# A change to a kernel

A Trainium2 kernel in raw Bass. Each change is traced through the code before it is run; then its result is given, and at the end why.

## The inputs

From the reference program:

~~~python
D_MODEL = 1024
BATCH = 1
SEQ = 256
DEPTH = 2
HEAD_DIM = 64
NSA_HEADS = 8
NSA_GROUPS = 2
CMP_BLOCK = 32
CMP_STRIDE = 16
CMP_HIDDEN = 256
SEL_BLOCK = 64
SEL_TOPK = 8
NSA_WINDOW = 512
SWA_HEADS = 8
SWA_GROUPS = 2
SWA_WINDOW = 128
FOX_HEADS = 8
FOX_GATE_BIAS = 3.0
Q_BLOCK = 128
REL_BUCKETS = 32
REL_MAX_DIST = 128
D_FF = 2816
N_BRANCH = 3
LN_EPS = 1e-5
DN_ALPHA = (2 * DEPTH) ** 0.25
DN_BETA = (8 * DEPTH) ** -0.25
W_A = NSA_HEADS * HEAD_DIM
KV_A = NSA_GROUPS * HEAD_DIM
W_B = SWA_HEADS * HEAD_DIM
KV_B = SWA_GROUPS * HEAD_DIM
W_C = FOX_HEADS * HEAD_DIM
D_IN = W_A + 6 * KV_A + 3 * NSA_HEADS + W_B + 2 * KV_B + 3 * W_C + FOX_HEADS
N_MIXERS = 2
SSD_D_INNER = 2 * D_MODEL
SSD_HEAD_DIM = 64
SSD_N_HEADS = SSD_D_INNER // SSD_HEAD_DIM
SSD_N_GROUPS = 4
SSD_HEADS_PER_GROUP = SSD_N_HEADS // SSD_N_GROUPS
SSD_D_STATE = 128
SSD_D_CONV = 4
SSD_CHUNK = 128
SSD_CONV_DIM = SSD_D_INNER + 2 * SSD_N_GROUPS * SSD_D_STATE
ATT_HEAD_DIM = 64
ROPE_THETA = 500000.0
def setup_inputs(seed=0):
    out = dict(first_inputs(seed))
    for name, value in second_inputs(seed + 1).items():
        if name != "x":
            out[name + "_2"] = value
    return out
def setup_inputs(seed=0):
    import zlib
    import numpy as np
    out = dict(_drawn_inputs(seed))
    spreads = {}
    factors = {'cmp_pe_k': 28.302,
     'cmp_pe_v': 5.167,
     'swa_sinks': 7.675,
     'fox_b_f': 39.64,
     'b_gate': 51.826,
     'ssd_conv_b_2': 3.151,
     'ssd_d_2': 30.103,
     'ssd_norm_w_2': 5.033,
     'moe_b_router_group_2': 18.366,
     'moe_b_router_expert_2': 6.492}
    for name, (base, spread) in spreads.items():
        noise = np.random.default_rng([zlib.crc32(name.encode()), seed]).standard_normal(out[name].shape)
        drawn = base * np.exp(spread * noise) if base else spread * noise
        out[name] = jnp.asarray(drawn.astype(out[name].dtype))
    for name, factor in factors.items():
        out[name] = (out[name] * factor).astype(out[name].dtype)
    return out
~~~

## The kernel

This version passes the check below. Parts that the changes do not touch are left out, as marked.

~~~python
from contextlib import ExitStack
import numpy as np
import concourse.bass as bass
from concourse import mybir
F32 = mybir.dt.float32
F32R = mybir.dt.float32r
I32 = mybir.dt.int32
ALU = mybir.AluOpType
ACT = mybir.ActivationFunctionType
AX = mybir.AxisListType.X
P = 128
D = 1024
S = 256
KT = D // P
TT = S // P
DEPTH = 2
HD = 64
SCALE = HD ** -0.5
NEG = -1e30
D_FF = 2816
CHUNK = 256
EXPERTS = 32
HIDDEN = 512
ALPHA = (2 * DEPTH) ** 0.25
LN_EPS = 1e-5
NC_CMP = 15
RING = 12
SLOT = 2048
AHEAD = RING - 2
# ... lines 30 to 35 stand in the diff
SLOTS = 64
class Signal:
    def __init__(self, sem, credit=0):
        self.sem = sem
        self.base = credit
        self.issued = credit
    def one(self):
        self.issued += 1
        return 1
    def at(self, n):
        return self.base + n
class Chain:
    def __init__(self, sem):
        self.sem = sem
        self.n = 0
    def link(self, eng, ins):
        self.n += 1
        ins.then_inc(self.sem, 1)
        eng.wait_ge(self.sem, self.n)
class WeightStream:
# ... lines 56 to 62 left out
        self.issued = RING
# ... lines 64 to 76 left out
    def issue(self, sp, upto):
        for pos in range(self.issued, min(upto, len(self.loads))):
# ... lines 79 to 81 left out
            for into, src in self.loads[pos]:
                sp.dma_start(into(self.slot(pos)), src).then_inc(self.landed[pos % RING], 16)
        self.issued = max(self.issued, upto)
# ... lines 85 to 118 left out
class Core:
    def __init__(self, nc, ctx, a, out):
# ... lines 121 to 125 left out
        def sb(name, shape):
            return ctx.enter_context(nc.sbuf_tensor(name, shape, F32))
        self.ring = sb("ring", [P, RING, SLOT])
        self.x = sb("x_rows", [P, TT, D])
        self.xT = sb("xT", [P, KT, S])
        self.norm = sb("norm_params", [P, 2, D])
        self.E = sb("bias_tiles", [P, 17 * 384])
        self.ident = sb("ident", [P, P])
        self.ones = sb("ones", [P, P])
# ... lines 135 to 140 stand in the diff
        self.scratch = nc.dram_tensor("bias_scratch", [16, 512], F32, kind="Internal").ap()
        self.slots_dram = nc.dram_tensor("slots_scratch", [DEPTH, EXPERTS, S], F32, kind="Internal").ap()
        self.over = ctx.enter_context(nc.sbuf_tensor("slots_overrun", [1, 1], I32))
        self.lent = 0
        self.open_arena()
        ctx.callback(self.close_arena)
        self.gates_dram = nc.dram_tensor("gates_scratch", [DEPTH, EXPERTS, S], F32, kind="Internal").ap()
        self.small = self.counted("small_loads_landed")
# ... lines 149 to 151 left out
        self.norm_loaded = self.counted("norm_params_landed")
        self.hid_full = self.counted("hidden_products_full")
        self.sg_full = self.counted("silu_full")
# ... lines 155 to 160 stand in the diff
        self.w_split = self.counted("weight_parts_ready")
        self.units_done = self.counted("weight_unit_products_done", credit=UNITS)
        self.h_hi = self.counted("hidden_upper_part_ready")
        self.x_new = self.counted("x_rows_ready")
        self.xT_ps = self.counted("xT_in_psum")
# ... lines 166 to 177 left out
        self.mix = self.counted("mixer_rows_ready")
# ... lines 179 to 187 left out
        self.dve_chain = Chain(ctx.enter_context(nc.semaphore("vector_chain")))
        self.act_chain = Chain(ctx.enter_context(nc.semaphore("scalar_chain")))
        self.dense = [DenseCounts(self, l) for l in range(DEPTH)]
        self.packed = [PackedCounts(self, l) for l in range(DEPTH)]
        landed = [ctx.enter_context(nc.semaphore(f"weights_landed_{n}")) for n in range(RING)]
        used = ctx.enter_context(nc.semaphore("weights_used"))
# ... lines 194 to 200 stand in the diff
        self.lent += 1
    def counted(self, name, credit=0):
        s = Signal(self.ctx.enter_context(self.nc.semaphore(name)), credit)
        self.counts.append(s)
        return s
    def next_stage(self):
        for s in self.counts:
            s.base = s.issued
# ... lines 209 to 215 stand in the diff
        self.etaken += n
        assert self.etaken <= 17 * 384
        return v
def window(view, offset, dims):
    return bass.AP(view.tensor, view.offset + offset, [view.ap[0]] + dims)
def setup_stage(c):
    nc, a, ps = c.nc, c.a, c.ps
    c.taken = 0
# ... lines 224 to 228 left out
    s = c.stream
    with nc.Block() as block:
        @block.sync
# ... lines 232 to 237 stand in the diff
            sp.dma_start(E_v[:, 16, :], a["c_causal"]).then_inc(c.small.sem, 16)
            sp.dma_start(c.tri[:, :, :], a["c_tri"]).then_inc(c.small.sem, 16)
            sp.dma_start(c.tiny[:, 0:2], a["c_cols"]).then_inc(c.small.sem, 16)
            s.issue(sp, RING + AHEAD)
        @block.scalar
        def _(act):
            act.wait_ge(c.setup_dve.sem, 2)
# ... lines 245 to 251 stand in the diff
                    m = pe.transpose(ps[:, 2 * t + k // 4, (k % 4) * P:(k % 4 + 1) * P],
                                     c.x[:, t, k * P:(k + 1) * P], c.ident[:, :])
            m.then_inc(c.setup_pe.sem, 1)
        @block.vector
        def _(dve):
            dve.memset(c.ones[:, :], 1.0)
            dve.memset(c.zeros[:, :], 0.0)
            dve.memset(c.tiny[:, 2:3], 0.0).then_inc(s.used, RING)
            dve.memset(c.tiny[:, 3:4], 0.0).then_inc(c.h_full.sem, 4)
            dve.memset(c.tiny[:, 8:9], 0.0).then_inc(c.units_done.sem, UNITS)
            dve.memset(c.tiny[:, 4:8], 0.0).then_inc(c.setup_dve.sem, 1)
            dve.wait_ge(c.setup_pe.sem, 1)
            dve.tensor_tensor(brow[0:16, :], ps[0:16, 7, :], bmask[0:16, :], ALU.add).then_inc(c.setup_dve.sem, 1)
            dve.wait_ge(c.setup_pe.sem, 2)
            for t in range(TT):
# ... lines 267 to 273 stand in the diff
    def __init__(self, c, chunks, source):
        self.chunks = chunks
        self.source = source
        self.loops = chunks // BODY
        self.tail = chunks % BODY
        self.pad = c.stream.align()
        self.pos = len(c.stream.loads)
        for n in range(3 * chunks):
            c.stream.add(source(n % RING, n // RING))
def issue_mlp(s, sp, mlp):
    p0 = mlp.pos
    s.issue(sp, p0 + RING)
    if mlp.loops > 1:
        with sp.Fori(1, mlp.loops) as i:
            for q in range(RING):
                sp.wait_ge(s.used, i * RING + (p0 + q - RING + 1))
                into, src = mlp.source(q, i)
                sp.dma_start(into(s.slot(q)), src).then_inc(s.landed[q], 16)
    s.issued = max(s.issued, p0 + RING * mlp.loops)
# ... lines 293 to 297 left out
def flip_bias_stage(c):
    c.taken = 0
# ... lines 300 to 302 left out
    with c.nc.Block() as block:
        @block.sync
        def _(sp):
            sp.dma_start(flip, c.a["c_flip"]).then_inc(c.small.sem, 16)
        @block.tensor
        def _(pe):
            pe.wait_ge(c.bias_landed.sem, 16)
            pe.wait_ge(c.small.sem, c.small.at(16))
            for h in range(N_TILES):
                if h >= 8:
                    sig = (c.aux_dve, c.aux_act)[h % 2]
                    pe.wait_ge(sig.sem, sig.at(h // 2 - 3))
                pe.matmul(c.ps[:, h % 8, 0:384], flip, E_v[:, h, :], start=True, stop=True).then_inc(c.aux_pe.sem, c.aux_pe.one())
        @block.vector
        def _(dve):
            for h in range(0, N_TILES, 2):
                dve.wait_ge(c.aux_pe.sem, c.aux_pe.at(h + 1))
                dve.tensor_copy(E_v[:, h, :], c.ps[:, h % 8, 0:384]).then_inc(c.aux_dve.sem, c.aux_dve.one())
        @block.scalar
        def _(act):
            for h in range(1, N_TILES, 2):
                act.wait_ge(c.aux_pe.sem, c.aux_pe.at(h + 1))
                act.activation(E_v[:, h, :], c.ps[:, h % 8, 0:384], ACT.Copy).then_inc(c.aux_act.sem, c.aux_act.one())
    c.small.issued += 16
    c.next_stage()
def mlp_stage(c, mlp, load_norm, load_first=None):
    c.close_arena()
    with ExitStack() as scope:
        def sb(name, shape, dtype=F32R):
            return scope.enter_context(c.nc.sbuf_tensor(f"{name}_{c.lent}", shape, dtype))
        w_parts = [[sb(f"weight_{part}_{b}", [P, UNIT]) for part in ("upper", "lower")] for b in range(UNITS)]
        x_parts = [sb(f"x_{part}", [P, KT, S]) for part in ("upper", "lower")]
        h_parts = [sb(f"hidden_{part}", [P, 2, S]) for part in ("upper", "lower")]
        hid = [sb(f"hidden_{b}", [P, S], F32) for b in range(2)]
        sg = [sb(f"silu_{b}", [P, S], F32) for b in range(2)]
        mlp_programs(c, mlp, load_norm, load_first, w_parts, x_parts, h_parts, hid, sg)
    c.open_arena()
# ... lines 340 to 345 stand in the diff
    def units(n):
        order = ((0, 0), (1, 0), (0, 1), (1, 1), (2, 0), (2, 1))
# ... lines 348 to 351 left out
    def part(b, which, slot):
        v = w_parts[b][which][:, :]
# ... lines 354 to 361 left out
    with nc.Block() as block:
        @block.sync
        def _(sp):
            if load_first:
                load_first(c, sp)
            issue_mlp(s, sp, mlp)
        @block.tensor
        def _(pe):
# ... lines 370 to 373 left out
            def chunk(i, n):
                for u, (slot, half, b) in enumerate(units(n)):
                    pe.wait_ge(c.w_split.sem, i * 6 * BODY + c.w_split.at(6 * n + u + 1))
                    w = [part(b, which, slot) for which in range(2)]
                    if u < 4:
# ... lines 379 to 381 left out
                        for k in range(KT):
                            for of_w, of_x in PARTS:
                                mm = pe.matmul(ps[:, 4 + m % 4, u % 2 * S:(u % 2 + 1) * S], w[of_w][:, k, :],
                                               x_parts[of_x][:, k, :], start=(k == 0 and (of_w, of_x) == PARTS[0]),
                                               stop=(k == KT - 1 and (of_w, of_x) == PARTS[-1]))
# ... lines 387 to 393 left out
                    mm.then_inc(c.units_done.sem, 1)
            pe.wait_ge(c.x_split.sem, c.x_split.at(4))
# ... lines 396 to 404 stand in the diff
                        act.wait_ge(s.landed[slot], i * 16 + slots0[slot])
                    act.wait_ge(c.units_done.sem, i * 6 * BODY + c.units_done.at(6 * n + u - UNITS + 1))
                    act.activation(part(b, 0, slot), source(slot, half), ACT.Copy).then_inc(c.w_hi.sem, 1)
# ... lines 408 to 411 left out
                    act.activation(sg[m % 2][:, :], ps[:, 4 + m % 4, 0:S], ACT.Silu).then_inc(c.sg_full.sem, 1)
            for part_k in range(4):
# ... lines 414 to 419 stand in the diff
                for u, (slot, half, b) in enumerate(units(n)):
                    dve.wait_ge(c.w_hi.sem, i * 6 * BODY + c.w_hi.at(6 * n + u + 1))
                    dve.tensor_tensor(part(b, 1, slot), source(slot, half), part(b, 0, slot).bitcast(F32),
                                      ALU.subtract).then_inc(c.w_split.sem, 1)
                for j in range(2):
# ... lines 425 to 432 left out
                    dve.tensor_tensor(h_parts[1][:, j, :], hid[m % 2][:, :], h_parts[0][:, j, :].bitcast(F32),
                                      ALU.subtract).then_inc(c.h_full.sem, 1)
            for part_k in range(4):
                k = slice(2 * part_k, 2 * part_k + 2)
                dve.wait_ge(c.x_hi.sem, c.x_hi.at(part_k + 1))
                dve.tensor_tensor(x_parts[1][:, k, :], c.xT[:, k, :], x_parts[0][:, k, :].bitcast(F32),
                                  ALU.subtract).then_inc(c.x_split.sem, 1)
            bodies(dve, chunk)
    for sig in (c.sg_full, c.h_full, c.h_hi):
        sig.issued += 2 * mlp.chunks
    for sig in (c.w_hi, c.w_split, c.units_done):
        sig.issued += 6 * mlp.chunks
    c.x_hi.issued += 4
    c.x_split.issued += 4
    c.next_stage()
def norm_loader(c, gamma, beta):
    def load(act):
        act.dma_start(c.norm[:, 0, :], gamma.partition_broadcast(P)).then_inc(c.norm_loaded.sem, 16)
        act.dma_start(c.norm[:, 1, :], beta.partition_broadcast(P)).then_inc(c.norm_loaded.sem, 16)
# ... lines 452 to 500 stand in the diff
                for t in range(TT):
                    pe.wait_ge(c.x_new.sem, c.x_new.at(t + 1))
# ... lines 503 to 512 stand in the diff
        self.copy = copy
        self.engine = engine
        self.needs = needs
        self.frees = frees
def run_projections(c, groups, pe=None, act=None, dve=None, banks=(4, 5, 6, 7), owed=0):
    s = c.stream
# ... lines 519 to 547 left out
def settle(c, pe, owed):
    if owed:
        pe.drain().then_inc(c.stream.used, owed)
# ... lines 551 to 556 left out
def feature_tiles(c, pos, cols, dst, engine, frees=0):
# ... lines 558 to 561 left out
    def __init__(self, q, k, nk, bias, values, extra=None, sink=None):
# ... lines 563 to 565 left out
        self.bias = bias
# ... lines 567 to 569 left out
def attention_stage(c, units, raw, nm, lsum, before=None):
    nc, ps, s = c.nc, c.ps, c.stream
    n = len(units)
    norm = c.norm[:, :, :].rearrange("p k n -> p (k n)")
# ... lines 574 to 582 left out
    with nc.Block() as block:
        @block.tensor
        def _(pe):
            for step in range(n + 3):
# ... lines 587 to 609 left out
                if 0 <= u < n:
# ... lines 611 to 615 left out
                    for slot, k0, col in blocks(u):
                        last = seen[slot] + 1 == sum(1 for b in blocks(u) if b[0] == slot)
# ... lines 618 to 622 left out
        def _(dve):
            ch = c.dve_chain
            for step in range(n + 4):
                u = step
                if u < n:
# ... lines 628 to 632 left out
                    ins = dve.scalar_tensor_tensor(sv, lay(u, ps[:, u % 2, :]), SCALE, un.bias, ALU.mult, ALU.add)
                    ins.then_inc(c.s_ready.sem, c.s_ready.one())
                    dve.wait_ge(c.s_ready.sem, c.s_ready.at(u + 1))
                    ch.link(dve, dve.tensor_reduce(mx[u % 2], sv, AX, ALU.max))
                    if un.sink is not None:
                        ins = dve.tensor_scalar(nm[:, u, :], mx[u % 2], -1.0, un.sink, ALU.mult, ALU.min)
                    else:
                        ins = dve.tensor_scalar(nm[:, u, :], mx[u % 2], -1.0, None, ALU.mult)
                    ins.then_inc(c.nm_ready.sem, c.nm_ready.one())
# ... lines 642 to 647 left out
        def _(act):
            for step in range(n + 2):
                u = step
                if u < n:
                    act.wait_ge(c.nm_ready.sem, c.nm_ready.at(u + 1))
                    sv = lay(u, sb_s[u % 3])
                    for slot in range(2):
                        ins = act.activation(sv[:, slot, :], sv[:, slot, :], ACT.Exp, bias=nm[:, u, slot:slot + 1],
                                             accum_out=lsum[:, u, slot:slot + 1])
                    ins.then_inc(c.p_ready.sem, c.p_ready.one())
# ... lines 658 to 667 left out
def transpose_mix(c, rows, outT, n):
# ... lines 669 to 677 left out
    def scalar(act):
        for g in range(n // 2):
            act.wait_ge(c.mixT_ps.sem, c.mixT_ps.at(g + 1))
            act.activation(outT[:, 2 * g:2 * g + 2, :], c.ps[:, 4 + g % 4, :].rearrange("p (f n) -> p f n", f=2),
                           ACT.Copy).then_inc(c.mixT.sem, c.mixT.one())
    return tensor, scalar
class MixPlan:
    def __init__(self, c, l):
        s, a = c.stream, c.a
        w = a["w_in"][l]
        def pair(c0, i):
            def part(g, h):
                lo, src = (2 * h + g) * HD, c0 + 256 * g + (2 * i + h) * HD
# ... lines 691 to 718 left out
    c.taken = 0
# ... lines 720 to 743 left out
def mix_projection_stage(c, plan, b, l):
# ... lines 745 to 764 left out
    def value_rows(pos, i):
        w = cols8(s.slot(pos))
        return Group(lambda bank: [[(bank[:, t * S:(t + 1) * S], c.xT[:, k, t * P:(t + 1) * P], w[:, k, :])
                                    for k in range(KT)] for t in range(TT)],
# ... lines 769 to 771 left out
    gf = Group(lambda bank: [[(bank[:, t * 32:(t + 1) * 32], c.xT[:, k, t * P:(t + 1) * P], wgf[:, k, 0:32])
                              for k in range(KT)] for t in range(TT)],
# ... lines 774 to 778 left out
              + [straight_tiles(plan.kc[i], b["kT"][:, 3 + 2 * i:5 + 2 * i, :]) for i in range(2)]
              + [value_rows(plan.vc[i], i) for i in range(2)] + [gf])
    with nc.Block() as block:
# ... lines 782 to 787 stand in the diff
            settle(c, pe, owed)
        @block.scalar
        def _(act):
            for dst, src in ((b["pe"], a["c_pe"][l]), (b["bf"], a["fox_b_f"][l].partition_broadcast(P)),
                             (b["sinks"], a["swa_sinks"][l].partition_broadcast(P)), (b["bgate"], a["c_bgate"][l])):
                act.dma_start(dst, src).then_inc(c.small.sem, 16)
            run_projections(c, groups, act=act)
        @block.vector
        def _(dve):
            run_projections(c, groups, dve=dve)
    c.small.issued += 64
    c.next_stage()
def mix_small_stage(c, plan, b):
    nc, s, ps = c.nc, c.stream, c.ps
    z2, hidT, hrow = b["z2"], b["hidT"], b["hrow"]
    zc = window(b["raw"], 0, [[16 * 2 * NC_CMP, 2], [2 * NC_CMP, 16], [1, 2 * NC_CMP]])
    with nc.Block() as block:
        @block.sync
        def _(sp):
            s.issue(sp, plan.proj_end + AHEAD)
# ... lines 808 to 843 left out
        def _(act):
# ... lines 845 to 847 left out
            act.activation(b["lt"][:, 1, :, :], b["lt"][:, 1, :, :], ACT.Ln, bias=c.ones[:, 0:1]).then_inc(c.aux_act.sem, c.aux_act.one())
            act.wait_ge(c.aux_pe.sem, c.aux_pe.at(1))
            for v in range(2):
                r = slice(64 * v, 64 * v + 2 * NC_CMP)
                ins = act.activation(hrow[r, :], ps[r, 4 + v, 0:CHUNK], ACT.Gelu_apprx_tanh)
            ins.then_inc(c.aux_act.sem, c.aux_act.one())
            act.wait_ge(c.aux_pe.sem, c.aux_pe.at(3))
            act.activation(hidT, ps[:, 4:6, 0:64].rearrange("p v (j n) -> p v j n", j=2)[:, :, :, 0:2 * NC_CMP],
                           ACT.Copy).then_inc(c.aux_act.sem, c.aux_act.one())
# ... lines 857 to 859 left out
        def _(dve):
            ch = c.dve_chain
            dve.wait_ge(c.small.sem, c.small.at(0))
            for v in range(2):
                ins = dve.tensor_tensor(window(b["raw"], v * 16 * 2 * NC_CMP, [[2 * NC_CMP, 16], [NC_CMP, 2], [1, NC_CMP]]),
                                        window(z2, v * 2 * P, [[1, 16], [P, 2], [8, NC_CMP]]),
                                        window(b["pe"], v * 16, [[1, 16], [0, 2], [0, NC_CMP]]), ALU.add)
            ins.then_inc(c.aux_dve.sem, c.aux_dve.one())
            for t in range(TT):
                ins = dve.tensor_tensor(b["lt"][:, 0, t, :], b["gf"][:, t, 24:32], b["bf"], ALU.add)
# ... lines 870 to 882 left out
def mix_units(c, b):
    def bias(h):
# ... lines 885 to 913 left out
def mix_combine_stage(c, b):
    nc = c.nc
    raw, nm, lsum, es, G = b["raw"], b["nm"], b["lsum"], b["es"], b["G"]
    rows = c.arena[:, 0:2 * 1536].rearrange("p (s n) -> p s n", s=2)
    outT_v = raw[:, 0:24, :, :].rearrange("p u s d -> p (u s d)").rearrange("p (f n) -> p f n", f=12)
    tensor, scalar = transpose_mix(c, rows, outT_v, 12)
    with nc.Block() as block:
        @block.vector
        def _(dve):
            ch = c.dve_chain
            dve.tensor_tensor(es, nm[:, 24:32, :], spread(b["sinks"], 2), ALU.subtract).then_inc(c.aux_dve.sem, c.aux_dve.one())
# ... lines 925 to 929 left out
            for br, col in ((0, 1), (1, 2), (2, 0)):
                gv = bass.AP(G.tensor, G.offset + col, [G.ap[0], [3, 8], [24, 2]])
                ins = dve.tensor_tensor(lsum[:, 8 * br:8 * br + 8, :], lsum[:, 8 * br:8 * br + 8, :], gv, ALU.mult)
# ... lines 933 to 943 left out
            dve.tensor_tensor(head_rows(0), head_rows(0), raw[:, 8:16, :, :], ALU.add).then_inc(c.mix.sem, c.mix.one())
        @block.scalar
        def _(act):
            act.wait_ge(c.aux_dve.sem, c.aux_dve.at(1))
            act.activation(es, es, ACT.Exp).then_inc(c.aux_act.sem, c.aux_act.one())
            scalar(act)
        @block.tensor
        def _(pe):
            pe.wait_ge(c.mix.sem, c.mix.at(1))
            tensor(pe)
# ... lines 954 to 956 left out
    nc, s, ps = c.nc, c.stream, c.ps
# ... lines 958 to 962 left out
        def _(sp):
            s.issue(sp, plan.end + AHEAD)
# ... lines 965 to 1001 left out
        def _(act):
            load_norm(act)
            for g in range(24):
                act.wait_ge(c.proj_full.sem, c.proj_full.at(g + 1))
                if g >= 2:
                    act.wait_ge(c.merged.sem, c.merged.at(g - 1))
                act.activation(sgm[g % 2], ps[:, 4 + g % 4, 0:S], ACT.Sigmoid, bias=b["bgate"][:, g:g + 1]
                               ).then_inc(c.gate_act.sem, c.gate_act.one())
        @block.vector
        def _(dve):
            ch = c.dve_chain
            for g in range(24):
                br, f = g // 8, g % 8
                dve.wait_ge(c.gate_act.sem, c.gate_act.at(g + 1))
                out = ps[:, 4 + g % 4, S:2 * S]
                if br == 0:
                    dve.tensor_tensor(mT[:, f, :], out, sgm[g % 2], ALU.mult).then_inc(c.merged.sem, c.merged.one())
                else:
                    tmp = tmps[g % 2]
                    dve.wait_ge(c.merged.sem, c.merged.at(g - 1))
                    ch.link(dve, dve.tensor_tensor(tmp, out, sgm[g % 2], ALU.mult))
                    dve.tensor_tensor(mT[:, f, :], mT[:, f, :], tmp, ALU.add).then_inc(c.merged.sem, c.merged.one())
# ... lines 1024 to 1041 left out
def ssd_mixer(c, plan, load_norm):
    nc, s, ps, a = c.nc, c.stream, c.ps, c.a
    c.taken = 0
# ... lines 1045 to 1059 left out
    rstd = c.take(S)
# ... lines 1061 to 1066 left out
    def z_group(i):
# ... lines 1068 to 1070 left out
        return Group(lambda bank: [[(bank[:, j * S:(j + 1) * S], w[:, k, j * P:(j + 1) * P], c.xT[:, k, :])
                                    for k in range(KT)] for j in range(2)], copy, "act", (plan.z[i],), 1)
    with nc.Block() as block:
        @block.sync
        def _(sp):
            for dst, src in ((cols[:, 0:152], a["c_ssd"]), (dtb, a["ssd_dt_bias_2"][0].partition_broadcast(P)),
# ... lines 1077 to 1082 stand in the diff
            for g in range(8 + 24):
                is_z = g < 8
                bank = 4 + g % 4
# ... lines 1086 to 1123 left out
        def _(act):
            for g in range(8):
                act.wait_ge(c.proj_full.sem, c.proj_full.at(g + 1))
                act.activation(zT[:, 2 * g:2 * g + 2, :], ps[:, 4 + g % 4, :].rearrange("p (j n) -> p j n", j=2),
                               ACT.Silu).then_inc(c.by_act.sem, c.by_act.one())
            for i in range(24):
                act.wait_ge(c.by_dve.sem, c.by_dve.at(i + 1))
                act.activation(xbc[:, i, :], conv[i % 2], ACT.Silu).then_inc(c.aux_act.sem, c.aux_act.one())
        @block.vector
        def _(dve):
            ch = c.dve_chain
            dve.wait_ge(c.small.sem, c.small.at(48))
            for i in range(24):
# ... lines 1137 to 1141 left out
                for k in (2, 1, 0):
                    d = 3 - k
                    ins = dve.scalar_tensor_tensor(y[:, d:S], u[:, 0:S - d], conv_w[:, i, k:k + 1], y[:, d:S], ALU.mult, ALU.add)
                    if k:
                        ch.link(dve, ins)
                ins.then_inc(c.by_dve.sem, c.by_dve.one())
# ... lines 1148 to 1152 left out
    with nc.Block() as block:
        @block.scalar
        def _(act):
            ch = c.act_chain
            act.wait_ge(c.aux_dve.sem, c.aux_dve.at(1))
            ch.link(act, act.activation(dt1, dt1, ACT.Exp, scale=-1.0))
            act.activation(alog, alog, ACT.Exp).then_inc(c.aux_act.sem, c.aux_act.one())
            act.activation(dt1, dt1, ACT.Ln, bias=c.ones[:, 0:1]).then_inc(c.aux_act.sem, c.aux_act.one())
# ... lines 1161 to 1204 left out
    with nc.Block() as block:
# ... lines 1206 to 1224 left out
        def _(dve):
            ch = c.dve_chain
            for step in range(NH + 3):
# ... lines 1228 to 1240 left out
                if h >= 0 and h % 2 == 1:
                    i = h // 2
                    dve.wait_ge(c.o_ps.sem, c.o_ps.at(h + 1))
                    ins = dve.scalar_tensor_tensor(xbc[:, i, :], xbc[:, i, :], dskip[:, i:i + 1], ps[:, 2 + i % 2, 0:S], ALU.mult, ALU.add)
                    ins.then_inc(c.o_raw.sem, c.o_raw.one())
# ... lines 1246 to 1248 left out
        def _(act):
            for h in range(NH):
                act.wait_ge(c.s_ready.sem, c.s_ready.at(h + 1))
                if h >= 2:
                    act.wait_ge(c.p_ready.sem, c.p_ready.at(h - 1))
                act.activation(dec[h % 2], diff[h % 2], ACT.Exp).then_inc(c.pt_ready.sem, c.pt_ready.one())
    c.next_stage()
    with nc.Block() as block:
        @block.sync
        def _(sp):
            s.issue(sp, plan.end + AHEAD)
        @block.scalar
        def _(act):
            load_norm(act)
            for i in range(16):
                act.activation(xbc[:, i, :], zT[:, i, :], ACT.Square).then_inc(c.aux_act.sem, c.aux_act.one())
            for g in range(PG):
                act.wait_ge(c.stat.sem, c.stat.at(g + 1))
                act.activation(diff[0][:, 0:S], diff[1][:, 0:S], ACT.Sqrt).then_inc(c.std.sem, c.std.one())
        @block.tensor
        def _(pe):
# ... lines 1270 to 1274 left out
            for r in range(8):
                pe.wait_ge(c.mix.sem, c.mix.at(r // 2 + 1))
# ... lines 1277 to 1286 left out
        def _(dve):
            ch = c.dve_chain
            for g in range(PG):
                dve.wait_ge(c.aux_pe.sem, c.aux_pe.at(g + 1))
                if g:
                    dve.wait_ge(c.std.sem, c.std.at(g))
                dve.tensor_scalar(diff[1][:, 0:S], ps[:, 4 + g, 0:S], 1.0 / 512, 1e-5, ALU.mult, ALU.add).then_inc(c.stat.sem, c.stat.one())
                dve.wait_ge(c.std.sem, c.std.at(g + 1))
                ch.link(dve, dve.reciprocal(rstd, diff[0][:, 0:S]))
                for i in range(4):
                    k = 4 * g + i
                    ins = dve.scalar_tensor_tensor(zT[:, k, :], zT[:, k, :], norm_w[:, k:k + 1], rstd, ALU.mult, ALU.mult)
                ins.then_inc(c.mix.sem, c.mix.one())
# ... lines 1300 to 1314 left out
def router_stage(c, plan, l):
    nc, s, ps, a = c.nc, c.stream, c.ps, c.a
    c.taken = EXPERTS * S
# ... lines 1318 to 1324 left out
    bias = c.take(36)
# ... lines 1326 to 1332 left out
    gT = c.take(S)
    def over(v, t_step, n):
        return bass.AP(v.tensor, v.offset, [v.ap[0], [t_step, 2], [0, n]])
    with nc.Block() as block:
        @block.sync
        def _(sp):
            sp.dma_start(bias[:, 0:4], a["moe_b_router_group_2"][l].partition_broadcast(P)).then_inc(c.small.sem, 16)
            sp.dma_start(bias[:, 4:36], a["moe_b_router_expert_2"][l].partition_broadcast(P)).then_inc(c.small.sem, 16)
            sp.dma_start(first, a["c_first"]).then_inc(c.small.sem, 16)
            sp.dma_start(iota, a["c_iota"]).then_inc(c.small.sem, 16)
            s.issue(sp, plan.router_end + AHEAD)
            sp.wait_ge(c.aux_dve.sem, c.aux_dve.at(7))
# ... lines 1345 to 1350 stand in the diff
            w = cols8(s.slot(plan.router))
            for t in range(TT):
                for k in range(KT):
                    m = pe.matmul(ps[:, 4, t * 64:t * 64 + 36], c.xT[:, k, t * P:(t + 1) * P], w[:, k, 0:36],
                                  start=(k == 0), stop=(k == KT - 1))
# ... lines 1356 to 1369 left out
        def _(act):
            act.wait_ge(c.aux_dve.sem, c.aux_dve.at(1))
            act.activation(eg, eg, ACT.Exp).then_inc(c.aux_act.sem, c.aux_act.one())
            act.wait_ge(c.aux_dve.sem, c.aux_dve.at(3))
            act.activation(sc[:, 5, :], sc[:, 5, :], ACT.Exp).then_inc(c.aux_act.sem, c.aux_act.one())
        @block.vector
        def _(dve):
# ... lines 1377 to 1385 left out
            dve.wait_ge(c.small.sem, c.small.at(64))
# ... lines 1387 to 1391 left out
            dve.tensor_tensor(eg, lg[:, :, 0:4], over(sc[:, 0, :], 1, 4), ALU.subtract).then_inc(c.aux_dve.sem, c.aux_dve.one())
            do(dve.tensor_scalar(og, og, 1.0, -NEG, ALU.subtract, ALU.mult))
            for t in range(TT):
                ins = dve.tensor_tensor(e32[:, t, :].rearrange("p (g n) -> p g n", g=4), lg[:, t, 4:36].rearrange("p (g n) -> p g n", g=4),
# ... lines 1396 to 1404 left out
            dve.tensor_tensor(sc[:, 5, :], sc[:, 0, :], sc[:, 3, :], ALU.subtract).then_inc(c.aux_dve.sem, c.aux_dve.one())
# ... lines 1406 to 1425 left out
    c.taken = kept
    return slots, iota
def experts_stage(c, mlp, l, load_norm, slots, iota):
    nc, ps, s = c.nc, c.ps, c.stream
# ... lines 1430 to 1445 left out
    c.taken = start
# ... lines 1447 to 1466 left out
    with nc.Block() as block:
        @block.sync
        def _(sp):
            issue_mlp(s, sp, mlp)
# ... lines 1471 to 1573 left out
        def _(act):
            load_norm(act)
            def spread_loads(parts, sem):
                for dst, src in parts:
                    act.dma_start(dst, src).then_inc(sem, 16)
            def packed():
# ... lines 1580 to 1584 left out
                def tokens_out(count):
                    act.wait_ge(K.gathered, count)
                    act.activation(xe, ps[:, 4:6, :].rearrange("p b (k n) -> p (b k) n", k=4), ACT.Copy).then_inc(K.xe_full, 1)
                tokens_out(1)
                with act.Fori(0, TURNS) as i:
# ... lines 1590 to 1593 left out
                    act.activation(hT, ps[:, 6, :].rearrange("p (j n) -> p j n", j=4), ACT.Copy).then_inc(K.hT_full, 1)
                    tokens_out(i + 2)
                    act.wait_ge(s.used, i * RING + (p0 + RING))
                    act.activation(y[:, 512:D], ps[:, 6, :], ACT.Copy).then_inc(K.y_full[1], 1)
# ... lines 1598 to 1655 left out
def dilated_mixer(c, plan, load_norm):
    nc, s, ps, a = c.nc, c.stream, c.ps, c.a
    c.taken = 0
# ... lines 1659 to 1684 left out
    def v_group(g, i):
        pos = plan.qkv[g * 6 + 4 + i]
        w = cols8(s.slot(pos))
        return Group(lambda bank: [[(bank[:, t * S:(t + 1) * S], c.xT[:, k, t * P:(t + 1) * P], w[:, k, :])
                                    for k in range(KT)] for t in range(TT)],
# ... lines 1690 to 1694 left out
    with nc.Block() as block:
        @block.sync
        def _(sp):
# ... lines 1698 to 1703 stand in the diff
            settle(c, pe, owed)
        @block.scalar
        def _(act):
            run_projections(c, groups, act=act)
            act.wait_ge(c.aux_dve.sem, c.aux_dve.at(2))
            act.activation(sinT, sinT, ACT.Sin)
            act.activation(cosT, cosT, ACT.Sin)
        @block.vector
        def _(dve):
            ch = c.dve_chain
            dve.wait_ge(c.small.sem, c.small.at(48))
            ch.link(dve, dve.tensor_copy(ang, pos_i))
            ch.link(dve, dve.tensor_scalar(ang, ang, c.tiny[:, 1:2], None, ALU.mult))
            for out, shift in ((sinT, 0.0), (cosT, 0.25)):
                ch.link(dve, dve.tensor_scalar(turns, ang, 1.0 / TWO_PI, shift, ALU.mult, ALU.add))
                ch.link(dve, dve.tensor_scalar(turns, turns, MAGIC, None, ALU.add))
                ch.link(dve, dve.tensor_scalar(turns, turns, MAGIC, None, ALU.subtract))
                ch.link(dve, dve.scalar_tensor_tensor(red, turns, -C1, ang, ALU.mult, ALU.add))
                ch.link(dve, dve.scalar_tensor_tensor(red, turns, -C2, red, ALU.mult, ALU.add))
                ch.link(dve, dve.scalar_tensor_tensor(red, turns, -C3, red, ALU.mult, ALU.add))
                ch.link(dve, dve.tensor_scalar(red, red, shift * TWO_PI, 3.1415925, ALU.add, ALU.min))
                dve.tensor_scalar(out, red, -3.1415925, None, ALU.max).then_inc(c.aux_dve.sem, c.aux_dve.one())
    c.small.issued += 48
    c.next_stage()
    with nc.Block() as block:
        @block.tensor
        def _(pe):
            for i in range(24):
                if i >= 4:
                    pe.wait_ge(c.by_dve.sem, c.by_dve.at(i - 3))
                pe.matmul(ps[:, 4 + i % 4, 0:S], rotm, qk[:, i, :], start=True, stop=True).then_inc(c.aux_pe.sem, c.aux_pe.one())
        @block.vector
        def _(dve):
            ch = c.dve_chain
            for i in range(24):
                dve.wait_ge(c.aux_pe.sem, c.aux_pe.at(i + 1))
                ins = dve.tensor_tensor(rot[:, (i % 2) * S:(i % 2 + 1) * S], ps[:, 4 + i % 4, 0:S], sinT, ALU.mult)
                ins.then_inc(c.by_dve.sem, c.by_dve.one())
                ch.link(dve, dve.tensor_tensor(qk[:, i, :], qk[:, i, :], cosT, ALU.mult))
                dve.tensor_tensor(qk[:, i, :], qk[:, i, :], rot[:, (i % 2) * S:(i % 2 + 1) * S], ALU.add)
# ... lines 1744 to 1751 left out
    c.taken = base_taken
    attention_stage(c, units, raw, nm, lsum)
    c.taken = base_taken
# ... lines 1755 to 1757 left out
    rows = c.take(1024).rearrange("p (s n) -> p s n", s=2)
# ... lines 1759 to 1762 left out
    with nc.Block() as block:
        @block.sync
        def _(sp):
            s.issue(sp, plan.end + AHEAD)
        @block.vector
        def _(dve):
# ... lines 1769 to 1773 left out
            for g in range(3):
                ins = dve.tensor_tensor(w[:, g, :], top, nmv[:, g, :], ALU.subtract)
            ins.then_inc(c.aux_dve.sem, c.aux_dve.one())
# ... lines 1777 to 1781 left out
            for g in range(3):
                ins = dve.tensor_tensor(w[:, g, :], w[:, g, :], den, ALU.mult)
            do(ins)
            hr = rows.rearrange("p s (h d) -> p h s d", h=8)
            for g in range(3):
                rg = raw[:, 8 * g:8 * g + 8, :, :]
                ins = dve.tensor_tensor(hr if g == 0 else rg, rg, spread(w[:, g, :].rearrange("p (u s) -> p u s", s=2), HD), ALU.mult)
            do(ins)
            do(dve.tensor_tensor(raw[:, 8:16, :, :], raw[:, 8:16, :, :], raw[:, 16:24, :, :], ALU.add))
            dve.tensor_tensor(hr, hr, raw[:, 8:16, :, :], ALU.add).then_inc(c.mix.sem, c.mix.one())
        @block.scalar
        def _(act):
            load_norm(act)
            act.wait_ge(c.aux_dve.sem, c.aux_dve.at(1))
            act.activation(w, w, ACT.Exp).then_inc(c.aux_act.sem, c.aux_act.one())
            scalar(act)
        @block.tensor
        def _(pe):
            pe.wait_ge(c.mix.sem, c.mix.at(1))
# ... lines 1801 to 1830 left out
        for l, (ffn1, mix, ffn2) in enumerate(plans):
# ... lines 1832 to 1862 left out
        norm_stage(c, 1.0, last=True)
# ... lines 1864 to 1869 left out
def constants():
# ... lines 1871 to 1894 left out
    p = np.arange(P) % 64
    k["c_cols"] = np.stack([(np.arange(P) >= 31).astype(f), np.where(p < 16, inv[p % 8], 0).astype(f)], 1)
    k["c_iota"] = np.concatenate([np.tile(np.arange(SLOTS, dtype=f), (P, 1)), (np.arange(P) % SLOTS)[:, None].astype(f)], 1)
    first = np.concatenate([8 - np.arange(4), 64 - np.arange(32)]).astype(f)
    k["c_first"] = np.tile(first, (P, 1))
# ... lines 1900 to 1905 left out
           "moe_w_up_2", "moe_w_down_2"]
def lay_out(inputs):
# ... lines 1908 to 1913 stand in the diff
    nw = np.asarray(inputs["ssd_norm_w_2"])[0].reshape(16, P).T
    dsk = np.repeat(np.asarray(inputs["ssd_d_2"])[0], HD).reshape(16, P).T
    arrays["c_ssd"] = np.ascontiguousarray(np.concatenate([cw, cbias, nw, dsk], 1))
    arrays.update(constants())
    return arrays
def kernel(**inputs):
# ... lines 1920 to 1922 left out
    arrays = lay_out(inputs)
    a = {n: nc.dram_tensor(f"in_{n}", v.shape, mybir.dt.from_np(v.dtype), kind="ExternalInput").ap() for n, v in arrays.items()}
# ... lines 1925 to 1928 left out
~~~

## The check

Each version is built for the chip and then run in the instruction-level simulator with its race detector on. The run must end, and the outputs must be finite and agree with the reference within bounds. A version can fail by a data race, a semaphore race, a deadlock, NaN or inf, wrong values, a read of memory that it has not written, or a refusal by the build. The simulator fills memory that was never written with NaN and refuses most reads of bytes that still belong to an earlier tile.

## Change 1, to the kernel above

~~~diff
--- before.py
+++ after.py
@@ -30,6 +30,8 @@
 BODY = 4
 UNITS = 4
 UNIT = SLOT // 2
+ARENA = 14440
+NORMS = 10
 SSD_T = 16
 XBC_T = 24
 N_UNITS = 40
@@ -135,6 +137,8 @@
         self.zeros = sb("zeros", [P, 512])
         self.tri = sb("tri", [P, TT, S])
         self.tiny = sb("tiny", [P, 64])
+        self.normT = sb("norm_params_transposed", [P, NORMS * 2 * KT])
+        self.norms_done = 0
         self.taken = 0
         self.etaken = 0
         self.ps = ctx.enter_context(nc.psum_tensor("ps", [P, 8, 512], F32))
@@ -155,6 +159,9 @@
         self.h_full = self.counted("hidden_full", credit=4)
         self.stat = self.counted("variance_ready")
         self.std = self.counted("std_ready")
+        self.rstd = self.counted("norm_scales_ready")
+        self.rows = self.counted("rows_scaled")
+        self.rows_pending = 0
         self.x_hi = self.counted("x_upper_parts_ready")
         self.x_split = self.counted("x_parts_ready")
         self.w_hi = self.counted("weight_upper_part_ready")
@@ -194,7 +201,7 @@
         self.stream = WeightStream(self.ring, landed, used)
     def open_arena(self):
         self.arena_scope = ExitStack()
-        self.arena = self.arena_scope.enter_context(self.nc.sbuf_tensor(f"arena_{self.lent}", [P, 14600], F32))
+        self.arena = self.arena_scope.enter_context(self.nc.sbuf_tensor(f"arena_{self.lent}", [P, ARENA], F32))
         self.taken = 0
     def close_arena(self):
         self.arena_scope.close()
@@ -209,7 +216,7 @@
     def take(self, n):
         v = self.arena[:, self.taken:self.taken + n]
         self.taken += n
-        assert self.taken <= 14600, self.taken
+        assert self.taken <= ARENA, self.taken
         return v
     def etake(self, n):
         v = self.E[:, self.etaken:self.etaken + n]
@@ -232,6 +239,7 @@
         def _(sp):
             sp.dma_start(c.x[:, :, :], a["x"][0].rearrange("(t p) n -> p t n", p=P)).then_inc(c.small.sem, 16)
             sp.dma_start(c.ident[:, :], a["c_ident"]).then_inc(c.small.sem, 16)
+            sp.dma_start(c.normT[:, :], a["c_norms"]).then_inc(c.small.sem, 16)
             sp.dma_start(rb[0:32, :], a["rel_bias"]).then_inc(c.small.sem, 16)
             sp.dma_start(onehot[0:32, :], a["c_onehot"]).then_inc(c.small.sem, 16)
             sp.dma_start(bmask[0:16, :], a["c_bmask"]).then_inc(c.small.sem, 16)
@@ -245,7 +253,7 @@
             act.dma_start(c.scratch, brow[0:16, :]).then_inc(c.stored.sem, 16)
         @block.tensor
         def _(pe):
-            pe.wait_ge(c.small.sem, 16 * 8)
+            pe.wait_ge(c.small.sem, 16 * 9)
             pe.matmul(ps[0:16, 7, :], rb[0:32, :], onehot[0:32, :], start=True, stop=True).then_inc(c.setup_pe.sem, 1)
             for t in range(TT):
                 for k in range(KT):
@@ -267,7 +275,7 @@
                 m = dve.tensor_copy(c.xT[:, :, t * P:(t + 1) * P],
                                     ps[:, 2 * t:2 * t + 2, :].rearrange("p b (k n) -> p (b k) n", k=4))
             m.then_inc(c.setup_dve.sem, 1)
-    c.small.issued += 128
+    c.small.issued += 144
     c.stored.issued += 16
     c.next_stage()
 class Mlp:
@@ -340,6 +348,7 @@
 PARTS = ((0, 0), (1, 0), (0, 1))
 def mlp_programs(c, mlp, load_norm, load_first, w_parts, x_parts, h_parts, hid, sg):
     nc, ps, s = c.nc, c.ps, c.stream
+    rows_pending = c.rows_pending
     p0 = mlp.pos
     slots0 = [s.value[p0 + q] for q in range(RING)]
     TURN = 2 * BODY
@@ -396,9 +405,11 @@
             bodies(pe, chunk)
             for b in range(4):
                 pe.matmul(ps[:, b, 0:1], c.zeros[0:1, 0:P], c.zeros[0:1, 0:1], start=False, stop=True)
+        @block.gpsimd
+        def _(pool):
+            finish_rows(c, pool)
         @block.scalar
         def _(act):
-            load_norm(act)
             def chunk(i, n):
                 for u, (slot, half, b) in enumerate(units(n)):
                     if half == 0:
@@ -414,6 +425,9 @@
                 k = slice(2 * part_k, 2 * part_k + 2)
                 act.activation(x_parts[0][:, k, :], c.xT[:, k, :], ACT.Copy).then_inc(c.x_hi.sem, 1)
             bodies(act, chunk)
+            if rows_pending:
+                act.wait_ge(c.rows.sem, c.rows.at(2))
+            load_norm(act)
         @block.vector
         def _(dve):
             def chunk(i, n):
@@ -452,49 +466,73 @@
         c.norm_loaded.issued += 32
     return load
 def norm_stage(c, weight, last=False):
-    nc, ps, s = c.nc, c.ps, c.stream
+    nc, ps = c.nc, c.ps
     c.taken = 0
     stats = c.take(2 * 2 * 6).rearrange("p (t h n) -> p t h n", t=2, h=2)
     mv = c.take(4).rearrange("p (t n) -> p t n", t=2)
-    rstd = c.take(4).rearrange("p (t n) -> p t n", t=2)
+    st = c.take(8).rearrange("p (t n) -> p t n", t=2)
+    gT = c.normT[:, c.norms_done * 2 * KT:(c.norms_done + 1) * 2 * KT]
+    c.norms_done += 1
+    def out_of_psum(t, k):
+        return c.xT[:, k, t * P:(t + 1) * P], ps[:, 4 + 2 * t + k // 4, (k % 4) * P:(k % 4 + 1) * P]
     with nc.Block() as block:
         @block.sync
         def _(sp):
             if last:
                 for t in range(TT):
-                    sp.wait_ge(c.x_new.sem, c.x_new.at(t + 1))
+                    sp.wait_ge(c.mix.sem, c.mix.at(t + 1))
                     sp.dma_start(c.out[0, t * P:(t + 1) * P, :], c.x[:, t, :]).then_inc(c.stored.sem, 16)
                 sp.wait_ge(c.stored.sem, c.stored.at(32))
         @block.vector
         def _(dve):
             ch = c.dve_chain
-            for t in range(TT):
+            def sums(t):
                 ch.link(dve, dve.scalar_tensor_tensor(c.x[:, t, :], c.x[:, t, :], ALPHA / weight,
                                                       ps[:, 2 * t:2 * t + 2, :].rearrange("p b n -> p (b n)"),
                                                       ALU.mult, ALU.add))
+            def variance(t):
                 for half in range(2):
                     ins = dve.bn_stats(stats[:, t, half, :], c.x[:, t, half * 512:(half + 1) * 512])
                 ch.link(dve, ins)
                 ch.link(dve, dve.bn_aggr(mv[:, t, :], stats[:, t, :, :].rearrange("p h n -> p (h n)")))
-                dve.tensor_scalar(rstd[:, t, 0:1], mv[:, t, 1:2], LN_EPS / weight ** 2, None, ALU.add).then_inc(c.stat.sem, c.stat.one())
+                dve.tensor_scalar(st[:, t, 0:1], mv[:, t, 1:2], LN_EPS / weight ** 2, None, ALU.add).then_inc(c.stat.sem, c.stat.one())
+            def scales(t):
+                dve.wait_ge(c.std.sem, c.std.at(t + 1))
+                ch.link(dve, dve.reciprocal(st[:, t, 2:3], st[:, t, 1:2]))
+                dve.scalar_tensor_tensor(st[:, t, 3:4], mv[:, t, 0:1], -1.0, st[:, t, 2:3], ALU.mult, ALU.mult
+                                         ).then_inc(c.rstd.sem, c.rstd.one())
+            sums(0)
+            variance(0)
+            sums(1)
+            scales(0)
+            variance(1)
+            scales(1)
             for t in range(TT):
-                dve.wait_ge(c.std.sem, c.std.at(t + 1))
-                ch.link(dve, dve.reciprocal(rstd[:, t, 0:1], rstd[:, t, 1:2]))
-                ch.link(dve, dve.tensor_scalar(c.x[:, t, :], c.x[:, t, :], mv[:, t, 0:1], rstd[:, t, 0:1], ALU.subtract, ALU.mult))
-                if t == 0:
-                    dve.wait_ge(c.norm_loaded.sem, c.norm_loaded.at(0))
-                ch.link(dve, dve.tensor_tensor(c.x[:, t, :], c.x[:, t, :], c.norm[:, 0, :], ALU.mult))
-                dve.tensor_tensor(c.x[:, t, :], c.x[:, t, :], c.norm[:, 1, :], ALU.add).then_inc(c.x_new.sem, c.x_new.one())
+                if last:
+                    dve.wait_ge(c.x_new.sem, c.x_new.at(t + 1))
+                    if t == 0:
+                        dve.wait_ge(c.norm_loaded.sem, c.norm_loaded.at(0))
+                    ch.link(dve, dve.tensor_tensor(c.x[:, t, :], c.x[:, t, :], c.norm[:, 0, :], ALU.mult))
+                    dve.tensor_tensor(c.x[:, t, :], c.x[:, t, :], c.norm[:, 1, :], ALU.add).then_inc(c.mix.sem, c.mix.one())
+                else:
+                    dve.wait_ge(c.xT_ps.sem, c.xT_ps.at(2 * t + 1))
+                    for k in range(4):
+                        dst, src = out_of_psum(t, k)
+                        dve.tensor_scalar(dst, src, gT[:, k:k + 1], gT[:, KT + k:KT + k + 1], ALU.mult, ALU.add)
         @block.scalar
         def _(act):
             for t in range(TT):
                 act.wait_ge(c.stat.sem, c.stat.at(t + 1))
-                act.activation(rstd[:, t, 1:2], rstd[:, t, 0:1], ACT.Sqrt).then_inc(c.std.sem, c.std.one())
+                act.activation(st[:, t, 1:2], st[:, t, 0:1], ACT.Sqrt).then_inc(c.std.sem, c.std.one())
+                act.wait_ge(c.rstd.sem, c.rstd.at(t + 1))
+                act.activation(c.x[:, t, :], c.x[:, t, :], ACT.Identity, scale=st[:, t, 2:3], bias=st[:, t, 3:4]
+                               ).then_inc(c.x_new.sem, c.x_new.one())
             if not last:
                 for t in range(TT):
-                    act.wait_ge(c.xT_ps.sem, c.xT_ps.at(t + 1))
-                    act.activation(c.xT[:, :, t * P:(t + 1) * P],
-                                   ps[:, 4 + 2 * t:6 + 2 * t, :].rearrange("p b (k n) -> p (b k) n", k=4), ACT.Copy)
+                    act.wait_ge(c.xT_ps.sem, c.xT_ps.at(2 * t + 2))
+                    for k in range(4, KT):
+                        dst, src = out_of_psum(t, k)
+                        act.activation(dst, src, ACT.Identity, scale=gT[:, k:k + 1], bias=gT[:, KT + k:KT + k + 1])
         @block.tensor
         def _(pe):
             if not last:
@@ -503,10 +541,22 @@
                     for k in range(KT):
                         m = pe.transpose(ps[:, 4 + 2 * t + k // 4, (k % 4) * P:(k % 4 + 1) * P],
                                          c.x[:, t, k * P:(k + 1) * P], c.ident[:, :])
-                    m.then_inc(c.xT_ps.sem, c.xT_ps.one())
+                        if k % 4 == 3:
+                            m.then_inc(c.xT_ps.sem, c.xT_ps.one())
     if last:
         c.stored.issued += 32
     c.next_stage()
+    c.rows_pending = c.norm_loaded.issued
+def finish_rows(c, pool):
+    if c.rows_pending:
+        pool.wait_ge(c.norm_loaded.sem, c.rows_pending)
+        for which, op in ((0, ALU.mult), (1, ALU.add)):
+            for t in range(TT):
+                ins = pool.tensor_tensor(c.x[:, t, :], c.x[:, t, :], c.norm[:, which, :], op)
+            ins.then_inc(c.rows.sem, c.rows.one())
+            if which == 0:
+                pool.wait_ge(c.rows.sem, c.rows.at(1))
+    c.rows_pending = 0
 class Group:
     def __init__(self, products, copy, engine, needs=(), frees=0):
         self.products = products
@@ -782,6 +832,9 @@
         @block.sync
         def _(sp):
             s.issue(sp, plan.cw1[0][0] + AHEAD)
+        @block.gpsimd
+        def _(pool):
+            finish_rows(c, pool)
         @block.tensor
         def _(pe):
             _, owed = run_projections(c, groups, pe=pe)
@@ -1077,6 +1130,9 @@
                              (alog, a["ssd_a_log_2"][0].partition_broadcast(P))):
                 sp.dma_start(dst, src).then_inc(c.small.sem, 16)
             s.issue(sp, plan.proj_end + AHEAD)
+        @block.gpsimd
+        def _(pool):
+            finish_rows(c, pool)
         @block.tensor
         def _(pe):
             owed = 0
@@ -1345,6 +1401,9 @@
             sp.dma_start(c.gates_dram[l], gT[0:32, :]).then_inc(c.stored.sem, 16)
             sp.dma_start(c.slots_dram[l], sT[0:32, :]).then_inc(c.stored.sem, 16)
             sp.wait_ge(c.stored.sem, c.stored.at(32))
+        @block.gpsimd
+        def _(pool):
+            finish_rows(c, pool)
         @block.tensor
         def _(pe):
             s.ready(pe, plan.router)
@@ -1698,6 +1757,9 @@
             for dst, src in ((masks, a["c_dilated"]), (rotm, a["c_rot"]), (pos_i, a["positions_2"][0].partition_broadcast(P))):
                 sp.dma_start(dst, src).then_inc(c.small.sem, 16)
             s.issue(sp, plan.proj_end + AHEAD)
+        @block.gpsimd
+        def _(pool):
+            finish_rows(c, pool)
         @block.tensor
         def _(pe):
             _, owed = run_projections(c, groups, pe=pe)
@@ -1908,6 +1970,9 @@
     arrays = {n: np.ascontiguousarray(inputs[n]) for n in _DIRECT}
     pe = [np.asarray(inputs[n]).reshape(DEPTH, 16, P).transpose(0, 2, 1) for n in ("cmp_pe_k", "cmp_pe_v")]
     arrays["c_pe"] = np.ascontiguousarray(np.concatenate(pe, 2))
+    rows = [inputs[n + p][l] for l in range(DEPTH) for n in ("ln1", "ln2", "ln3") for p in ("_g", "_b")]
+    rows += [inputs["ln_" + p + "_2"][i, j] for i in range(DEPTH) for j in range(2) for p in ("g", "b")]
+    arrays["c_norms"] = np.ascontiguousarray(np.stack([np.asarray(r) for r in rows]).reshape(2 * NORMS * KT, P).T)
     arrays["c_bgate"] = np.ascontiguousarray(np.asarray(inputs["b_gate"]).reshape(DEPTH, 24, P).transpose(0, 2, 1))
     cw = np.asarray(inputs["ssd_conv_w_2"])[0].reshape(4, 24, P).transpose(2, 1, 0).reshape(P, 96)
     cbias = np.asarray(inputs["ssd_conv_b_2"])[0].reshape(24, P).T
~~~

### Trace

1. The hunks in order.
 - Constants: `ARENA = 14440`, `NORMS = 10`.
 - Core: new SBUF `normT` [128, 160], `norms_done`, semaphores `rstd` and `rows`, `rows_pending = 0`; arena 14600 to 14440 with its assert.
 - Setup: one more DMA on `small`; wait 16*8 to 16*9; issued 128 to 144.
 - `mlp_programs`: a gpsimd program `finish_rows`; `load_norm` moves to the end of the scalar program, behind a wait on `rows`.
 - `norm_stage`: rows scaled on ScalarE, gamma and beta applied to `xT` out of PSUM banks 4..7, two `xT_ps` counts per t; the last stage still applies `c.norm` to `c.x` and counts `mix`.
 - `finish_rows`: GpSimd multiplies and adds `c.norm` into `c.x`. Called in mix projection, SSD, router and dilated stages.
 - `lay_out`: `c_norms`.

2. Space. The arena loses 160 floats (640 B) and `normT` gains 160 floats. In bytes per partition: ring 98304, x, xT and norm 24576, E 26112, ident and ones 1024, zeros and tri 4096, tiny 256, normT 640, arena 57760: 212768, plus `over`. The usable limit is about 208 KiB. The total equals the previous one. In the MLP the arena is closed and replaced by 8*4096 + 2*8192 + 2*2048 + 4*1024 = 57344 bytes, below 57760. Does some stage take between 14440 and 14600? The `take` sums of SSD, attention and experts are left out, so this remains a small unknown.

3. Setup counts. The DMAs on `small` are x, ident, normT, rb, onehot, bmask, causal, tri, tiny: nine, so 144. PE waits 144 before the block ends, so `normT` is written before any `gT` read. The issued count agrees, so `small.at(16)` in the flip stage counts from 144. Closed.

4. Layout of `c_norms`. Twenty rows of 1024 stacked, reshaped to (160, 128) and transposed: column `row*8 + k`, partition p holds feature `k*128 + p`. `gT` for norm n starts at 16n: gamma in columns 0..7, beta in 8..15. `xT[p, k, s]` is feature `k*128 + p`, so `gT[:, k:k+1]` and `gT[:, KT+k:...]` fit. Norm order: ln1, ln2, ln3 per layer (indices 0..5), then four for the second model (6..9), the last never using its slice. The stage calls are largely left out; the loop `for l, (ffn1, mix, ffn2)` agrees with the order.

5. `norm_stage` on VectorE and ScalarE. DVE: `sums(0)` linked, `variance(0)` to stat 1, `sums(1)`, `scales(0)` waits std 1. ACT: stat 1, Sqrt, std 1, then waits rstd 1. DVE takes the reciprocal (linked), then `st[3] = mv * -1 * st[2]`, rstd 1. ACT writes `x[0] = x*rstd - mean*rstd`, x_new 1, then waits stat 2. DVE runs `variance(1)` on `x[1]`, stat 2, and waits std 2. ACT gives std 2, DVE rstd 2, ACT writes `x[1]`, x_new 2. No cycle: std t+1 needs only stat t+1 and earlier rstd counts.
 Could `x[0]` be overwritten while bn_stats still reads it? rstd 1 follows the linked bn_stats. Every st column is written before its read: column 0 by stat, 1 by std, 2 by the link, 3 by rstd. The Trainium skill (ScalarE) gives scale and bias as per-partition pointer operands, so the Identity form is legal and computes the same normalised row.

6. PSUM banks. PE waits x_new 1, transposes k = 0..3 into bank 4 (xT_ps 1), k = 4..7 into bank 5 (2); then for t = 1 banks 6 (3) and 7 (4). DVE waits 1 for bank 4 and 3 for bank 6; ACT waits 2 for bank 5 and 4 for bank 7. Each bank has one writer and one reader, ordered. While ACT reads bank 5, PE writes 6 or 7 and DVE reads 4 or 6. `sums(1)` reads banks 2 and 3 while PE writes 4 and 5. The two engines write disjoint k of `xT`. No collision. `tensor_scalar` has one PSUM tensor and two F32 pointer scalars, which the VectorE rules accept.

7. The last stage. ACT x_new t+1, DVE waits it, waits `norm_loaded.at(0)` at t = 0, multiplies (linked), adds, counts `mix`. SP waits `mix.at(t+1)` rather than x_new, so the store follows the add. `c.mix` is a counted signal whose base is renewed by `next_stage`. Closed.

8. `finish_rows`. `pool.wait_ge(c.norm_loaded.sem, c.rows_pending)`, where `rows_pending` is the cumulative issued count, 32 after the first norm, 64 after the second. The multiplies for t = 0, 1 run, the second counts rows 1, the pool waits `at(1)`, then the adds, rows 2. Does the count on t = 1 also cover t = 0? The Trainium skill's GPSIMD page warns that Q7 cores are not synchronised by program order, but each core takes its instructions in turn and the instruction completes when all eight are done. Each core has therefore finished its t = 0 share. The read of the product is behind the wait. Operands are all SBUF, which GpSimd can access.

9. Is `c.norm` overwritten too early? In the MLP, `rows_pending` is saved before the pool program clears `c.rows_pending`, so ACT waits `rows.at(2)` before the new DMAs. Trip 1 (first MLP) has rows_pending 0: the pool does nothing and `load_norm` issues directly. In the mixers the printed `load_norm` stands in a later block than `finish_rows`, and attention, which uses `c.norm` as scratch, also follows that block. In the experts stage `load_norm` is first, but the router stage finished the rows. The next load thus never increments `norm_loaded` while an older wait is open, so the wait has only one set of increments to meet. Whether SSD or dilated borrow `c.norm` in their first block stands in omitted lines.

10. Who reads or writes `c.x` while the pool finishes it? Printed MLP, projection and router products use `c.xT`. The first printed rewrite is `sums(t)` in the next norm stage, after the block ends. Experts start a block after the router. Each norm but the last, which applies its rows itself, is followed by one of the five patched stages: mix after ln1, MLP after ln2 and after the first layer's ln3, SSD, router or dilated afterwards. No norm is left without its affine rows.

11. Could the moved load deadlock? The pool waits for DMAs issued in an earlier stage and, with `at(1)`, for its own multiplies; ACT's wait comes after its bodies, so PE and DVE are not held by it. `rows.at(2)` uses the stage's base, and `one()` twice raises issued by 2, matching. `rows` and `rstd` are made through `counted`, so `next_stage` renews them. Closed.

12. Weighing. The riskiest new access is the GpSimd update of `c.x` from `c.norm` beside the next load; `act.wait_ge(c.rows.sem, c.rows.at(2))` and the block boundaries close it. The PSUM split closes by separate banks. What remains is an unseen arena peak above 14440 or an unseen borrower of `c.norm`. No printed line fails, so the forecast is a pass.

Verdict before the run: it passes the check (chance of passing: 84 in 100).

### Result

The version passed the check.

## Why change 1 passed

A near version failed with a data race:

~~~text
RaceCondition: Single-core race (core 0)
WRITE(norm_params) without proper synchronization with prior op READ(norm_params) which is Pool instruction #11, but this WRITE is only synchronized with Pool instructions through #9. The current op is SDMA packets on HWDGE queue of Activation (qActDynamicHW) engines 0,1,2,3,4,5,6,7,8,9,10,11,12,13,14,15 (#9 on engine 0).
Prior Instruction I-5473 :  PL TensorTensor out=[dt.float32@x_rows_set+1024:[[2048, 128], [1, 1024]]] in=[dt.float32@x_rows_set+1024:[[2048, 128], [1, 1024]], dt.float32@norm_params_set:[[2048, 128], [1, 1024]]] op=AluOpType.mult  update:S[rows_scaled]++1
[cut]
~~~

From that version to this one:

~~~diff
--- before.py
+++ after.py
@@ -349,4 +349,5 @@
 def mlp_programs(c, mlp, load_norm, load_first, w_parts, x_parts, h_parts, hid, sg):
     nc, ps, s = c.nc, c.ps, c.stream
+    rows_pending = c.rows_pending
     p0 = mlp.pos
     slots0 = [s.value[p0 + q] for q in range(RING)]
@@ -425,4 +426,6 @@
                 act.activation(x_parts[0][:, k, :], c.xT[:, k, :], ACT.Copy).then_inc(c.x_hi.sem, 1)
             bodies(act, chunk)
+            if rows_pending:
+                act.wait_ge(c.rows.sem, c.rows.at(2))
             load_norm(act)
         @block.vector
~~~

The easiest place to break is the reuse of `c.norm` in the MLP stage. `finish_rows` makes GpSimd multiply and add `c.x` by `c.norm[:, which, :]`, while ScalarE's `load_norm` starts DMAs that overwrite both rows of `c.norm`. Placing `load_norm(act)` after `bodies(act, chunk)` makes the overlap rarer in time but orders nothing.

The ordering line is `act.wait_ge(c.rows.sem, c.rows.at(2))`. Count 1 comes with the t = 1 multiply and count 2 with the t = 1 add, so the wait covers the last reads of gamma and beta. `rows_pending = c.rows_pending` keeps the flag before `finish_rows` sets it to 0; with it, the first MLP, which has no rows to finish, skips the wait.

The near version differs only in these lines. Its message names the pair: the Activation-queue DMA's write of `norm_params` against Pool instruction #11, the t = 1 multiply that raises `rows_scaled`, with synchronisation only through #9. The deciding rule, that a write needs an ordering after a prior read of the same bytes, is the message's own.

In the printed mixers `load_norm` stands in a later block than `finish_rows`; in the experts stage, the router's block comes first.

On a chip. No chip run of this version is shown, and a pass in the simulator leaves that open.

The trace in hindsight. Step 9 decided it: it saw that the saved flag and ACT's wait for `rows.at(2)` protect `c.norm`, the exact lines the near version lacks.

Step 6 has one false clause: "`sums(1)` reads banks 2 and 3 while PE writes 4 and 5". PE's transposes wait for x_new 1, which ACT gives only after rstd 1, and DVE issues `scales(0)` after the linked `sums(1)`; the two do not overlap. The conclusion of no collision stands.

The pass settles, for the simulator, the open doubts of steps 2 and 9: arena peaks fit 14440, and no unseen borrower of `c.norm` raced. The stage order in steps 4 and 10 rested partly on left-out lines.

To carry over. When work that reads a shared parameter buffer moves to another engine, check that the next DMA into that buffer waits for that engine's last read, and that a build-time flag guarding the wait is saved before it is cleared.
